# A change to a kernel

A Trainium2 kernel in raw Bass. Each change is traced through the code before it is run; then its result is given, and at the end why.

## The inputs

From the reference program:

~~~python
D_MODEL = 1024
BATCH = 1
SEQ = 256
DEPTH = 2
HEAD_DIM = 64
DIL_PAIRS = ((128, 1), (512, 4), (2048, 16))
N_DIL_GROUPS = len(DIL_PAIRS)
DIL_HEADS_PER_GROUP = 4
DIL_HEADS = N_DIL_GROUPS * DIL_HEADS_PER_GROUP
SB_HEADS = 4
DIL_WIDTH = DIL_HEADS * HEAD_DIM
SB_WIDTH = SB_HEADS * HEAD_DIM
DIL_OUT_WIDTH = DIL_HEADS_PER_GROUP * HEAD_DIM
N_BRANCHES = 2
IN_COLS = 3 * DIL_WIDTH + 3 * SB_WIDTH + N_BRANCHES * D_MODEL
D_FF = 2816
CONV_WIDTH = 3
ROPE_THETA = 500000.0
ROPE_DIM = HEAD_DIM // 4
Q_BLOCK = 128
NORM_EPS = 1e-5
MAX_POS_OFFSET = 4096
MASK_VALUE = -1e30
CHUNK = 64
N_MEM = 256
EPS = 1e-6
NEG_INF = -1e30
H_A = 8
DH_A = 64
D_LAT = 128
H_IDX = 8
DH_IDX = 64
TOPK_MAX = 256
H_B = 4
DH_B = 64
H_C = 16
H_C_KV = 2
G_C = H_C // H_C_KV
DH_C = 64
WINDOW = 128
WIN_CHUNKS = WINDOW // CHUNK
BAND = (WIN_CHUNKS + 1) * CHUNK
H_X = 4
DH_X = 64
D_FF_2 = 4 * D_MODEL
N_BUCKETS = 32
MAX_DIST = 1024
H_BIAS = H_A + H_B + H_C
N_EVEN = (DEPTH + 1) // 2
N_ODD = DEPTH // 2
def setup_inputs(seed=0):
    out = dict(first_inputs(seed))
    for name, value in second_inputs(seed + 1).items():
        if name != "x":
            out[name + "_2"] = value
    return out
def setup_inputs(seed=0):
    import zlib
    import numpy as np
    out = dict(_drawn_inputs(seed))
    spreads = {}
    factors = {'od_sinks_2': 8.0}
    for name, (base, spread) in spreads.items():
        noise = np.random.default_rng([zlib.crc32(name.encode()), seed]).standard_normal(out[name].shape)
        drawn = base * np.exp(spread * noise) if base else spread * noise
        out[name] = __import__('jax').numpy.asarray(drawn.astype(out[name].dtype))
    for name, factor in factors.items():
        out[name] = (out[name] * factor).astype(out[name].dtype)
    return out
~~~

## The kernel

This version passes the check below. Parts that the changes do not touch are left out, as marked.

~~~python
from contextlib import ExitStack
import concourse.bass as bass
import numpy as np
from concourse import mybir
F32 = mybir.dt.float32
F32R = mybir.dt.float32r
BF16 = mybir.dt.bfloat16
I32 = mybir.dt.int32
ALU = mybir.AluOpType
ACT = mybir.ActivationFunctionType
AX = mybir.AxisListType
P = 128
# ... lines 13 to 165 left out
def build_network(nc, a, out):
# ... lines 167 to 225 left out
    with ExitStack() as ctx:
# ... lines 227 to 250 left out
        small = sb("small", [P, 16, 16])
# ... lines 252 to 341 left out
        chain = sem("chain")
# ... lines 343 to 415 left out
        diff_step = sem("diff_step")
        diff_sq = sem("diff_sq")
        diff_sum = sem("diff_sum")
# ... lines 419 to 918 left out
        def _(pe):
            def half_chunk(n, h, hi, lo, k0, outs, first, final, stream=None, at=(0, 0), middle=None):
# ... lines 921 to 928 left out
                if 0 < m < HL:
# ... lines 930 to 944 left out
                    if stream:
                        stream["turn_to"](place + stream["ahead"])
# ... lines 947 to 967 left out
                if stream:
                    stream["turn_to"](place + stream["ahead"])
            def turned_half(n, h, bank0, stream=None):
# ... lines 971 to 979 left out
                for k0 in range(0, kh, step):
                    if stream and k0:
                        stream["need"](place(2 * h + 1))
                    for f in range(2):
# ... lines 984 to 993 left out
                        if stream and k0 == f == h == 0:
                            stream["turn_to"](3)
# ... lines 996 to 1107 left out
            def stream(tag, l, src, ready, gs=(0, 1, 2, 3), spares=(0, 0, 0), ahead=2, each=False, rest=False, shares=None):
                turned, waited = [0], [0]
                def turn_to(i):
# ... lines 1111 to 1126 left out
                def need(i):
                    while waited[0] <= i:
                        turn_to(3 if rest and waited[0] == 1 else waited[0] + ahead - 1)
# ... lines 1130 to 1136 left out
                return dict(turn_to=turn_to, need=need, place=gs.index, ahead=ahead)
# ... lines 1138 to 1249 left out
            def memory_stream(l):
                return dict(turn_to=lambda i: None, need=lambda g: pe.wait_ge(mem_lo, 4 * l + g + 1), place=(0, 1, 2, 3).index, ahead=0)
# ... lines 1252 to 1262 left out
            sx = dict(turn_to=lambda i: None, need=lambda g: pe.wait_ge(x_lo, g + 1), place=(0, 1, 2, 3).index, ahead=0)
# ... lines 1264 to 1281 left out
            for l in range(DEPTH):
# ... lines 1283 to 1395 left out
                tall_job(("pa", l), mhi, mlo, 4, lambda tt, c: 4 + 2 * c + tt, True, True, last=lambda: sm["turn_to"](0))
                sm["turn_to"](1)
                sf = stream("xf", l, x, x_half(x_count("mix", l)), rest=True)
                wide_job(("out1", l, 0), mhi, mlo, [yb(0, 0), yb(1, 0)], stream=sm,
                         middles={1: lambda: sm["turn_to"](3)})
                wide_job(("out1", l, 1), mhi, mlo, [yb(0, 1), yb(1, 1)], before={2: lambda: sf["turn_to"](1)})
# ... lines 1402 to 1409 left out
                def down(b):
                    pe.wait_ge(ulo, NFB * l + b + 1)
                    tall_job(("down", l, b), mhi, mlo, 2 * (b % 4), lambda tt, c: yb(tt, c), b == 0, b == NFB - 1,
                             inside=(lambda: sx["turn_to"](1)) if l + 1 < DEPTH else None)
# ... lines 1414 to 1425 left out
            for l in range(DEPTH):
# ... lines 1427 to 1432 left out
                sx["turn_to"](1)
# ... lines 1434 to 1470 left out
                    elif k[0] == "ka":
                        taken("uk")
                        taken("ck")
                        bank = group_bank(key)
                        for b in range(2):
                            mm = nc.tensor.matmul(bank[:, b * SEQ:(b + 1) * SEQ], ukT[:, 2 * k[1] + b, :], kicT[:, 1, :], start=True, stop=True)
                        mm.then_inc(pe_grp, 1)
                    else:
                        bank = group_bank(key)
                        nc.tensor.matmul(bank, kicT[:, 1, k[1] * P:k[1] * P + P], uv, start=True, stop=True).then_inc(pe_grp, 1)
                def odd_group(k):
                    g = k[1]
                    if g < 4:
                        pe.wait_ge(ev_act, evs_act2(l, "in2", g // 2))
                        turn_blocks(("qk2", l, g), blocks_of(2 * P * g))
                    else:
                        pe.wait_ge(kdup_ready, 2)
                        turn_blocks(("qk2", l, g), [kdup2(tt, kv) for kv in range(2) for tt in range(TT)])
                def groups_at(s):
                    for k in (EVEN_GROUPS if even else ODD_GROUPS).get(s, ()):
                        (even_group if even else odd_group)(k)
                def in2_half(p, h):
                    j = order[p]
                    banks = in2_banks(l, p)
                    c, half_of = divmod(h, 2)
                    n = min(512, cols - 512 * j)
                    half_chunk(plan.jobs["in2", l, j][c], half_of, mhi, mlo, c * (KD // 2), [[(0, n, banks[tt])] for tt in range(TT)],
                               c == 0, c == 1, sx if p == 0 else None)
                last = len(order) - 1
                for s in range(4 * last + (0 if even else 2)):
                    p, h = divmod(s, 4)
                    if h == 0 and p >= 2:
                        pe.wait_ge(ev_act, evs_act2(l, "in2", order[p - 2]))
                    groups_at(s)
                    in2_half(p, h)
                if even:
                    groups_at(4 * last)
                    pe.wait_ge(ev_act, evs_act2(l, "in2", order[-3]))
                    taken("qkb", 2)
                    us, u0 = units_of["even", l], first_unit["even", l]
                    _, turn, values = attention_steps(("even", l))
                    def scores(s):
                        fours = [(u0 + 4 * s + j, us[4 * s + j]) for j in range(4)]
                        for qt in range(TT):
                            pair = fours[2 * qt:2 * qt + 2]
                            pe.wait_ge(at_t, u0 + 4 * s - (0 if qt or not s else 2))
                            for u, d in pair:
                                (_, _, q, k), = d["parts"]
                                nc.tensor.matmul(scores_of(u, d), q, k, start=True, stop=True).then_inc(at_s, 1)
                    def both_of(step, s):
                        step(4 * s)
                        step(4 * s + 2)
                    so = stream("o2", l, o_nat, lambda h: pe.wait_ge(dsa_spread, 2 * (l // 2) + 2) if h else pe.wait_ge(diff_ready, TT * (l // 2 + 1)),
                                O2_GROUPS[0], shares=dsa_spread_at)
                    pe.wait_ge(ev_act, evs_act2(l, "in2", order[-2]))
                    scores(0)
                    in2_half(last, 0)
                    groups_at(99)
                    scores(1)
                    in2_half(last, 1)
                    taken("qkb", 3)
                    scores(2)
                    both_of(turn, 0)
                    in2_half(last, 2)
                    scores(3)
                    both_of(turn, 1)
                    in2_half(last, 3)
                    scores(4)
                    both_of(turn, 2)
                    pe.wait_ge(ev_act, evs_act2(l, "in2", order[-1]))
                    scores(5)
                    both_of(turn, 3)
                    for s in range(4):
                        both_of(values, s)
                    scores(6)
                    both_of(turn, 4)
                    pe.wait_ge(diff_taken, TT * (l // 2) + 1)
                    scores(7)
                    both_of(turn, 5)
                    both_of(values, 4)
# ... lines 1551 to 1557 stand in the diff
                else:
                    n_odd = HG * (l // 2)
                    def turn_weights(g):
                        pe.wait_ge(shares_spread, n_odd + g + 1)
                        if g == 0:
                            pe.wait_ge(heads_out, n_odd + 2)
                        if g == 1:
                            pe.wait_ge(at_t, first_unit["odd", l] + len(units_of["odd", l]) - 2)
                        s = odd_spread(g)
                        turn_blocks(("o2", l, g), [s[:, SEQ * qt + P * b:SEQ * qt + P * b + P] for b in range(2) for qt in range(TT)])
                    def need_heads(g):
                        if g == 1:
                            turn_weights(2)
                            turn_weights(3)
                        pe.wait_ge(heads_lo, n_odd + g + 1)
                    so = dict(turn_to=lambda i: None, need=need_heads, place=O2_GROUPS[1].index, ahead=0)
                    pe.wait_ge(grp_dve, plan.by_number[plan.groups["qk2", l, 4]][2])
                    taken("qk2", 1)
                    scores, turn, values = attention_steps(("odd", l))
                    n = len(units_of["odd", l])
                    def both_of(step, i):
                        step(i)
                        step(i + 2)
                    both_of(scores, 0)
                    in2_half(last, 2)
                    both_of(scores, 4)
                    both_of(turn, 0)
                    in2_half(last, 3)
                    for i in range(8, n, 4):
                        both_of(scores, i)
                        both_of(turn, i - 4)
                        if i == 8:
                            pe.wait_ge(ev_act, evs_act2(l, "in2", order[-1]))
                            odd_group(("qk2", 2))
                        if i == 12:
                            taken("qk2", 2)
                            odd_group(("qk2", 3))
                        if i == 16:
                            pe.wait_ge(grp_dve, plan.by_number[plan.groups["qk2", l, 3]][2])
                        if i == 24:
                            pe.wait_ge(heads_out, n_odd + 1)
                            turn_weights(0)
                        both_of(values, i - 8)
                    turn_weights(1)
                    both_of(turn, n - 4)
                    pe.wait_ge(grp_dve, plan.by_number[plan.groups["o2", l, 0]][2])
                    both_of(values, n - 8)
                    pe.wait_ge(grp_dve, plan.by_number[plan.groups["o2", l, 1]][2])
                    half_chunk(plan.jobs["out2", l, 0][0], 0, mhi, mlo, 0, [[(0, 512, y2b(tt, 0))] for tt in range(TT)], True, False, so)
                    both_of(values, n - 4)
                wide_job(("out2", l, 0), mhi, mlo, [y2b(0, 0), y2b(1, 0)], stream=so, ks=O2_CHUNKS[l % 2], skip=l % 2)
                wide_job(("out2", l, 1), mhi, mlo, [y2b(0, 1), y2b(1, 1)], ks=O2_CHUNKS[l % 2])
                sxx = stream("xx", l, x, x_quarters(x_count("y2", l)), each=True)
                memory_half(l, "k", 0, 2)
                sxx["turn_to"](0)
                memory_half(l, "k", 1, 2, middle=lambda: sxx["turn_to"](3))
                def query(tt, gs):
                    n = plan.jobs["wq", l][0]
                    for g in gs:
                        m = 2 * n + g // 2
                        if tt == 0:
                            if g % 2 == 0:
                                wait_lo(pe, m)
                            sxx["need"](g)
                        wh, wl = (w[:, m % HL, :].rearrange("p (k n) -> p k n", k=KD // 2) for w in (whi, wlo))
                        o = ps[:, 6 + tt, 0:SEQ]
                        rows_ = slice(tt * P, tt * P + P)
                        for k in (2 * g, 2 * g + 1):
                            nc.tensor.matmul(o, mhi[:, k, rows_], wh[:, k % 4, :], start=k == 0, stop=False)
                            m0 = nc.tensor.matmul(o, mhi[:, k, rows_], wl[:, k % 4, :], start=False, stop=False)
                            m1 = nc.tensor.matmul(o, mlo[:, k, rows_], wh[:, k % 4, :], start=False, stop=k == KD - 1)
                        if tt == 0:
                            sxx["turn_to"](g + 2)
                            if g == 3:
                                m1.then_inc(q_out, 1)
                        elif g % 2:
                            m0.then_inc(pe_out, 1)
                            m1.then_inc(pe_out, 1)
                def turn_query(tt):
                    pe.wait_ge((q0_ready, q1_ready)[tt], l + 1)
# ... lines 1638 to 1658 left out
                def first_up():
                    def turn_to(tt, g):
# ... lines 1661 to 1686 left out
                    for g in range(3):
                        turn_to(0, g)
# ... lines 1689 to 1691 left out
                    turn_to(0, 3)
# ... lines 1693 to 1696 left out
                    turn_to(1, 0)
                    high(1, 0, 2)
                    high(0, 0, 3)
                    turn_to(1, 1)
                    high(1, 0, 3)
                    for g in range(4):
                        high(0, 1, g)
                        if g < 2:
                            turn_to(1, g + 2)
# ... lines 1706 to 2240 left out
        def _(dve):
# ... lines 2242 to 2753 left out
            for l in range(DEPTH):
# ... lines 2755 to 2813 left out
                                                             op0=ALU.mult, op1=ALU.add)
                        if i == 0:
                            link(ins)
                        else:
                            ins.then_inc(idx_used, 1)
                            dve.wait_ge(idx_used, t + 1)
                def top_rounds(qt, r0, r1):
                    nk = causal(qt)
                    top = small[:, 13, 0:8]
                    c = cand[qt][:, 0:nk]
                    for r in range(r0, r1):
                        link(nc.vector.max(top, c))
                        link(nc.vector.match_replace(c, top, c, SENTINEL))
                    if r1 == TOPK // 8:
                        nc.vector.tensor_scalar(out_of_top[qt], c, SENTINEL / 2, BIG, ALU.is_gt, ALU.mult).then_inc(sel_ready, 1)
                def odd_keys():
                    dve.wait_ge(ev_act, evs_act2(l, "in2", 2))
                    kd = kdup.rearrange("p (t k i d) -> p t k i d", t=TT, k=2, i=2)
                    for tt in range(TT):
                        ins = nc.vector.tensor_copy(kd[:, tt], proj[:, tt, 1024:1152].rearrange("p (k d) -> p k d", d=HD).unsqueeze(2)
                                                    .to_broadcast([P, 2, 2, HD]))
                    ins.then_inc(kdup_ready, 1)
                def qk2_take(g):
                    key = ("qk2", l, g)
                    group_ready(dve, key)
                    if g < 4:
                        nc.vector.tensor_scalar(blocks(qT, 2 * g), group_bank(key), -SCALE, None, ALU.mult).then_inc(grp_dve, 1)
                    else:
                        nc.vector.tensor_copy(blocks(qT, 2 * g), group_bank(key)).then_inc(grp_dve, 1)
                def even_step(s):
                    if s == 8:
                        latent_sums()
                    if s == 9:
                        latent_out()
                    if s == 10:
                        lambda_sums()
                    if s in (11, 12):
                        index_sum(0, 2 * (s - 11))
                        index_sum(0, 2 * (s - 11) + 1)
                    if 13 <= s <= 15:
                        top_rounds(0, (0, 3, 6)[s - 13], (3, 6, 8)[s - 13])
                    if 15 <= s <= 18:
                        index_sum(1, s - 15)
                    if s >= 18:
                        top_rounds(1, (0, 3, 6)[s - 18], (3, 6, 8)[s - 18])
                def odd_step(s):
                    if s == 5:
                        qk2_take(0)
                    if s == 8:
                        odd_keys()
                    if s == 9:
                        qk2_take(4)
                last = 4 * (len(order) - 1)
                for s in range(last + (1 if even else 2)):
                    if even:
                        if s < 18:
                            split_half(n0 + min(s + 3, last + 3))
                        even_step(s)
                        split_half(n0 + min(s + 3, last + 3))
                    else:
                        odd_step(s)
                        split_half(n0 + min(s + 3, last + 3))
                split_half(n0 + last + 3)
                if even:
                    nlam = small[:, 7, 2:3]
                    n0 = 2 * plan.jobs["out2", l, 0][0]
                    def diff_out(qt):
                        dve.wait_ge(at_o, first_unit["even", l] + 4 * HB - 2 + 2 * qt)
                        r, total = (t[:, qt, 0:2 * HB].rearrange("p (h m) -> p h m", m=2)[:, :, 0] for t in (rden, den))
                        link(nc.vector.reciprocal(r, total))
                        nc.vector.tensor_tensor(heads_of(o_nat, qt, 512, HB, P), ps[:, (6, 2)[qt], :].rearrange("p (h d) -> p h d", d=P),
                                                r.unsqueeze(2).to_broadcast([P, HB, P]), ALU.mult).then_inc(diff_taken, 1)
                    def diff_total(qt):
                        dve.wait_ge(diff_sq, TT * (l // 2) + qt + 1)
                        total = small[:, 2 + qt, 0:HB]
                        link(nc.vector.tensor_reduce(total, heads_of(o_nat, qt, 0, HB, P), AX.X, ALU.add))
                        nc.vector.tensor_scalar(total, total, P * EPS2, None, ALU.add).then_inc(diff_sum, 1)
                    def even_before(s):
                        if s == 6:
                            dsa_shares(0)
                            diff_out(0)
                            diff_out(1)
# ... lines 2896 to 2901 stand in the diff
                            dve.wait_ge(lam_exp, 1)
                            link(nc.vector.tensor_tensor(nlam, small[:, 7, 1:2], small[:, 7, 0:1], ALU.subtract))
# ... lines 2904 to 2911 stand in the diff
                    def dsa_scale(g):
                        key = ("o2", l, g)
                        group_ready(dve, key)
                        dve.wait_ge(dsa_out, 2 * (l // 2) + g + 1)
                        nc.vector.tensor_tensor(dsa_heads_at(g), group_bank(key), dsa_heads_at(g), ALU.mult).then_inc(grp_dve, 1)
                    def dsa_low(g):
                        dve.wait_ge(dsa_hi, 2 * (l // 2) + g + 1)
                        nc.vector.tensor_tensor(blocks(mlo, 2 * g), dsa_heads_at(g), blocks(mhi, 2 * g).bitcast(F32), ALU.subtract).then_inc(dsa_lo, 1)
                    attention(("even", l), even_before, even_between)
                    split_half(n0 + 1)
                    stream_lo("o2", l, mhi, mlo, gs=(2,), col=sub_col)
                else:
                    n_odd = HG * (l // 2)
                    def sink_args(part):
                        heads = slice(8 * part, 8 * part + 8)
                        dve.wait_ge(at_t, first_unit["odd", l] + 16 * (part + 1))
                        nc.vector.tensor_tensor(small[:, 14:16, heads], low[:, :, heads], nsink[:, heads].unsqueeze(1).to_broadcast([P, TT, 8]),
                                                ALU.subtract).then_inc(sink_arg, 1)
                    def weights(part):
                        heads = slice(8 * part, 8 * part + 8)
                        r = rden[:, :, heads]
                        dve.wait_ge(at_e, first_unit["odd", l] + 16 * (part + 1))
                        dve.wait_ge(sink_exp, part + 1)
                        link(nc.vector.tensor_tensor(r, den[:, :, heads], small[:, 12:14, heads], ALU.add))
                        nc.vector.reciprocal(r, r).then_inc(weights_ready, 1)
                    def scale_heads(g):
                        key = ("o2", l, g)
                        group_ready(dve, key)
                        dve.wait_ge(heads_out, n_odd + g + 1)
                        o = odd_heads_at(g)
                        nc.vector.tensor_tensor(o, group_bank(key), o, ALU.mult).then_inc(grp_dve, 1)
                    def heads_low(g):
                        dve.wait_ge(heads_hi, n_odd + g + 1)
                        nc.vector.tensor_tensor(blocks(mlo, 2 * g), odd_heads_at(g), blocks(mhi, 2 * g).bitcast(F32),
                                                ALU.subtract).then_inc(heads_lo, 1)
                    def odd_between(i, ahead):
                        if ahead and i == 12:
                            sink_args(0)
                        elif ahead and i == 28:
                            sink_args(1)
                        elif ahead and i == 32:
                            scale_heads(1)
                        elif not ahead and i == 0:
                            split_half(n0 + 1)
                        elif not ahead and i == 4:
                            split_half(n0 + 2)
                        elif not ahead and i == 12:
                            qk2_take(3)
                        elif not ahead and i == 16:
                            weights(0)
                        elif not ahead and i == 32:
                            weights(1)
                            split_half(n0 + 3)
                    n0 = 2 * plan.jobs["out2", l, 0][0]
                    split_half(n0)
                    attention(("odd", l), each=odd_between)
                g0, g1, g2, g3 = O2_GROUPS[l % 2]
                n0 = 2 * plan.jobs["out2", l, 0][0]
                if even:
                    stream_lo("o2", l, mhi, mlo, gs=(g1,), col=sub_col)
                    split_half(n0 + 2)
                    dsa_scale(0)
                    dsa_scale(1)
                    dsa_low(0)
                    dsa_low(1)
                    split_half(n0 + 4)
                else:
                    for g in (2, 3):
                        scale_heads(g)
                    for g in (2, 3):
                        heads_low(g)
                    split_half(n0 + 4)
                split_half(n0 + 7)
                def before_second():
                    split_half(n0 + 10)
                add_normed("y2", l, [("out2", l, 0), ("out2", l, 1)], None, y2b, before_second)
                stream_lo("xx", l, mhi, mlo, row=gain_row["xx", l], gs=(0,))
                split_half(n0 + 11)
                stream_lo("xx", l, mhi, mlo, row=gain_row["xx", l], gs=(1, 2, 3))
                squares(("xx", l), lambda tt: x[:, tt, :], D, (0,))
# ... lines 2992 to 3146 left out
~~~

## The check

Each version is built for the chip and then run in the instruction-level simulator with its race detector on. The run must end, and the outputs must be finite and agree with the reference within bounds. A version can fail by a data race, a semaphore race, a deadlock, NaN or inf, wrong values, a read of memory that it has not written, or a refusal by the build. The simulator fills memory that was never written with NaN and refuses most reads of bytes that still belong to an earlier tile.

## Change 1, to the kernel above

~~~diff
--- before.py
+++ after.py
@@ -1551,7 +1551,6 @@
                     both_of(turn, 6)
                     both_of(values, 5)
                     both_of(turn, 7)
-                    so["turn_to"](0)
                     both_of(values, 6)
                     so["turn_to"](1)
                     both_of(values, 7)
@@ -2896,6 +2895,7 @@
                         if s == 7:
                             diff_total(0)
                         if s == 8:
+                            diff_total(1)
                             dsa_shares(1)
                     def even_between(s):
                         if s == 0:
@@ -2904,8 +2904,6 @@
                             link(nc.vector.tensor_scalar(nlam, nlam, -LAM_INIT, None, ALU.add))
                         if s == 5:
                             split_half(n0)
-                        if s == 7:
-                            diff_total(1)
                     def dsa_shares(g):
                         dve.wait_ge(at_e, first_unit["even", l] + 4 * HB + 8 * (g + 1))
                         nc.vector.reciprocal(rden[:, :, dsa_slots(g)], den[:, :, dsa_slots(g)]).then_inc(dsa_weights, 1)
~~~

### Trace

1. Hunks in order.
 - PE, even layer: `so["turn_to"](0)` between `both_of(turn, 7)` and `both_of(values, 6)` is removed; it touches an o2 group bank, `pe_grp` and the wait on `diff_ready`.
 - DVE `even_before`: `diff_total(1)` is added at `s == 8`, ahead of `dsa_shares(1)`; it touches `small[:, 3, 0:HB]`, `o_nat`, `diff_sq`, `chain` and `diff_sum`.
 - DVE `even_between`: the same call leaves `s == 7`. The call count stays one.

2. Does group position 0 still get turned? `turned, waited = [0], [0]` keeps a count, and `need` runs `turn_to(... waited[0] + ahead - 1)` in a loop. Elsewhere `sf["turn_to"](1)` opens the `xf` stream without a printed call for 0, and `sxx["turn_to"](0)` is followed by `sxx["turn_to"](3)`, while the later needs cover all four groups. Both uses fit a cumulative call. The body of `turn_to` is left out. On that reading `so["turn_to"](1)` turns positions 0 and 1, in the same order, after values 6. The o2 group order and the `pe_grp` increments do not change, because values 6 turns no group.

3. PE sequence for the tail. Before: turn 7, position 0, values 6, position 1, values 7. After: turn 7, values 6, positions 0 and 1, values 7. `both_of(values, 6)` calls units 24 and 26, and `both_of(values, 7)` calls 28 and 30. The first no longer sits behind the wait `diff_ready >= TT * (l // 2 + 1)`, which is 2 at l = 0. The second still does.

4. Can values 6 need position 0? Its operands are the turned weights of step 6 and V, neither produced by the o2 turn. The turn writes a group bank and values write attention output banks. A turn that comes later than before cannot overwrite a bank sooner. Values 6 coming sooner is guarded by the waits in `attention_steps`, whose lines are left out. The diff outputs in banks 6 and 2 are read by `diff_out(0)` and `diff_out(1)` at step 6. PE waits `diff_taken >= TT * (l // 2) + 1` before scores 7, which covers only the first of them directly. The wait for the other bank, if values 6 uses it, is not printed.

5. DVE, `diff_total(1)` at l = 0: it waits `diff_sq >= 2`, reduces `heads_of(o_nat, 1, 0, HB, P)` into `small[:, 3, 0:4]`, links, then adds `P * EPS2` and increments `diff_sum`. `diff_total(0)` at step 7 still comes first, so `diff_sum` goes 1, then 2, from one engine in program order. The reduce-to-add dependency has `link`, the completion wait that the Trainium skill's Vector page asks of a same-engine read after write.

6. Is there a cycle through `diff_ready`? PE reaches that wait after turn 7 and values 6. DVE now reaches `diff_total(1)` after the rest of step 7 of `attention`. Any evacuation of turn 7 there has its PE producer already issued ahead of the wait. An evacuation that needed values 6 would not be held by this wait either, since values 6 now precedes it. So the two moves agree with each other: the producer of the sum is later, and so is the PE wait on it.

7. Does ACT close a cycle? ACT supplies the exponentials. A cycle would close if ACT waited on `diff_sum` 2 before an exponential that the remainder of DVE step 7 needs. `diff_sq` itself is demanded no earlier than before. The ACT lines are left out, so this is neither shown nor excluded. `dsa_shares(1)` waits `at_e >= first_unit + 16 + 16`, the last exponentials, and stood at step 8 already. `diff_total(1)` adds before it only the `diff_sq` wait and the `link` on its own reduce.

8. Can the later reduce meet an overwrite of columns 0 to 511 of `o_nat`, row tile 1? The printed DVE write that names `o_nat`, in `diff_out`, goes to column 512 on. The DSA heads are handled as `dsa_heads_at(g)`, multiplied with a group bank and subtracted against `blocks(mhi, 2 * g)`, so they have the turned layout. Whether that view shares storage with `o_nat` is left out. `small` rows 2 and 3 are not touched by `nlam` in row 7 or `top` in row 13.

9. Later consumers: `stream_lo("o2", ..., gs=(2,))` follows `attention` on DVE, and PE reaches `so["turn_to"](1)` with no need of it. `dsa_scale` uses `dsa_out` and later groups. Neither feeds values 6.

10. Weighing. No printed line loses its producer, and semaphore totals and group order hold. The riskiest access is the delayed read of `o_nat` in `diff_total(1)`; the write before it is ordered by `dve.wait_ge(diff_sq, TT * (l // 2) + qt + 1)`, and its result reaches PE through `diff_ready` ahead of the o2 turn. The leading residual risk is an unseen ACT wait that would close a cycle, then an unseen alias. The forecast is a pass.

Verdict before the run: it passes the check (chance of passing: 73 in 100).

### Result

The version passed the check. It also gave the right result on a Trainium2 chip.

## Why change 1 passed

A near version failed with a data race:

~~~text
RaceCondition: Single-core race (core 0)
READ(small) without proper synchronization with prior op WRITE(small) which is DVE instruction #909, but this READ is only synchronized with DVE instructions through #908.
Prior Instruction I-13753 : DVE TensorReduce wait:S[diff_sq]>=1 out=[dt.float32@small_set+32:[[256, 128], [1, 4]]] in=[dt.float32@o_nat_set:[[2048, 128], [128, 4], [1, 128]]] op=AluOpType.add axis=AxisListType.X  update:S[chain]++1
Current Instruction I-865 :  PL TensorTensor wait:S[diff_sum]>=1 out=[dt.float32@small_set+64:[[256, 128], [1, 4]]] in=[dt.float32@small_set+32:[[256, 128], [1, 4]], dt.float32@small_set:[[256, 128], [1, 4]]] op=AluOpType.pow  update:S[diff_step]++1
~~~

From that version to this one:

~~~diff
--- before.py
+++ after.py
@@ -2894,7 +2894,7 @@
                             diff_out(1)
                         if s == 7:
-                            diff_total(1)
                             diff_total(0)
                         if s == 8:
+                            diff_total(1)
                             dsa_shares(1)
                     def even_between(s):
~~~

The easiest place to break was the order of the two `diff_total` calls. Both increment the same `diff_sum`, so a count of 1 does not say which total is ready. Here `diff_total(0)` still runs at `s == 7` and `diff_total(1)` follows at `s == 8`. The first increment therefore comes from the final `tensor_scalar` on `small[:, 2, 0:4]`, after the linked reduce of that row.

The near version called `diff_total(1)` first within `s == 7`. Its first `diff_sum` increment belonged to row 3. The Pool `pow` instruction I-865 waits `S[diff_sum]>=1` and reads `small_set+32`, which is row 2 at 16 elements a row. The reduce that writes row 2, I-13753, is DVE #909, and the Pool wait covers DVE only through #908, likely the last instruction of `diff_total(1)`. Nothing ordered that read after the reduce.

The rule comes from the message and the code: a wait on a shared count covers only work done before the increment that meets it. The PE edit keeps both turns: the pass fits a cumulative `so["turn_to"](1)`, whose body is left out. The `diff_ready` wait now likely falls after values 6, matching the later second total. The chip run is reported as right too.

The trace in hindsight. Step 5 decided it: it kept `diff_total(0)` first and counted `diff_sum` as 1, then 2. It did not name the Pool reader that depends on that order, and step 10 ranked the delayed `o_nat` read as riskier, though the near run failed on `small`. Step 2 inferred the cumulative `turn_to`; steps 4, 7 and 8 left open the values waits, the ACT order and a possible alias of `o_nat`; step 9 took as given, without a printed turn order, that PE does not need the `stream_lo` of group 2. The pass shows no deadlock, reported race or wrong value from these in this version. It does not show which left-out lines give that protection.

To carry over. When calls that increment one shared semaphore are moved or reordered, check which call makes each count and whether the reader waiting on that count reads the data of that same call.
